# A change to a kernel

A Trainium2 kernel in raw Bass. Each change is traced through the code before it is run; then its result is given, and at the end why.

## The inputs

From the reference program:

~~~python
D_MODEL = 1024
BATCH = 1
SEQ = 256
DEPTH = 2
CHUNK = 64
N_A_LAYERS = DEPTH // 2
N_B_LAYERS = DEPTH - N_A_LAYERS
HEAD_DIM = 64
MIX_WIDTH = D_MODEL
MEM_HEADS = 4
MEM_WIDTH = MEM_HEADS * HEAD_DIM
MIXER_WIDTH = MIX_WIDTH - MEM_WIDTH
POOL_WINDOWS = (2, 4, 8, 16)
POOL_GROUPS = len(POOL_WINDOWS)
POOL_GROUP_WIDTH = MIXER_WIDTH // POOL_GROUPS
ATTN_HEADS = MIXER_WIDTH // HEAD_DIM
KV_HEADS = 4
GQA_GROUP = ATTN_HEADS // KV_HEADS
WINDOW = 128
WINDOW_CHUNKS = WINDOW // CHUNK
ROT_DIM = HEAD_DIM // 4
ROPE_THETA = 500000.0
D_FF = ((8 * D_MODEL // 3 + 127) // 128) * 128
N_MEM = 256
EPS = 1e-6
NEG_INF = -1e30
kernel_name = 'hybrid_pool_swa_sink_yoco_encoder'
_drawn_inputs = setup_inputs
def setup_inputs(seed: int = 0) -> dict:
    key = jax.random.key(seed)
    ks = jax.random.split(key, 26)
    def nrm(k, shape, fan_in):
        return jax.random.normal(k, shape, jnp.float32) * (fan_in ** -0.5)
    def gain(k, shape):
        return 1.0 + 0.05 * jax.random.normal(k, shape, jnp.float32)
    start = jax.random.randint(ks[2], (BATCH, 1), 0, 4096, dtype=jnp.int32) * CHUNK
    positions = (start + jnp.arange(SEQ, dtype=jnp.int32)[None, :]).astype(jnp.int32)
    return {
        'x': jax.random.normal(ks[0], (BATCH, SEQ, D_MODEL), jnp.float32),
        'mem': jax.random.normal(ks[1], (BATCH, N_MEM, D_MODEL), jnp.float32),
        'positions': positions,
        'ffn1_norm': gain(ks[3], (DEPTH, D_MODEL)),
        'ffn1_w_gate_up': nrm(ks[4], (DEPTH, D_MODEL, 2 * D_FF), D_MODEL),
        'ffn1_w_down': nrm(ks[5], (DEPTH, D_FF, D_MODEL), D_FF),
        'mix_norm': gain(ks[6], (DEPTH, D_MODEL)),
        'w_in': nrm(ks[7], (DEPTH, D_MODEL, MIX_WIDTH), D_MODEL),
        'w_out': nrm(ks[8], (DEPTH, MIX_WIDTH, D_MODEL), MIX_WIDTH),
        'pool_w': nrm(ks[9], (N_A_LAYERS, POOL_GROUPS, POOL_GROUP_WIDTH, POOL_GROUP_WIDTH), POOL_GROUP_WIDTH),
        'pool_scale': gain(ks[10], (N_A_LAYERS, MIXER_WIDTH)),
        'attn_q_norm': gain(ks[11], (N_B_LAYERS, HEAD_DIM)),
        'attn_sinks': 0.5 * jax.random.normal(ks[12], (N_B_LAYERS, ATTN_HEADS), jnp.float32),
        'kv_norm': gain(ks[13], (D_MODEL,)),
        'w_kv': nrm(ks[14], (D_MODEL, 2 * KV_HEADS * HEAD_DIM), D_MODEL),
        'k_norm': gain(ks[15], (HEAD_DIM,)),
        'mem_norm': gain(ks[16], (DEPTH, D_MODEL)),
        'w_mem_kv': nrm(ks[17], (DEPTH, D_MODEL, 2 * MEM_WIDTH), D_MODEL),
        'mem_q_norm': gain(ks[18], (DEPTH, HEAD_DIM)),
        'mem_k_norm': gain(ks[19], (DEPTH, HEAD_DIM)),
        'ffn2_norm': gain(ks[20], (DEPTH, D_MODEL)),
        'ffn2_w_gate_up': nrm(ks[21], (DEPTH, D_MODEL, 2 * D_FF), D_MODEL),
        'ffn2_w_down': nrm(ks[22], (DEPTH, D_FF, D_MODEL), D_FF),
    }
def setup_inputs(seed=0):
    import zlib
    import numpy as np
    out = dict(_drawn_inputs(seed))
    spreads = {}
    factors = {'attn_q_norm': 8.0,
     'attn_sinks': 8.0,
     'kv_norm': 7.912,
     'k_norm': 8.0,
     'mem_norm': 8.0,
     'mem_q_norm': 8.0,
     'mem_k_norm': 8.0}
    for name, (base, spread) in spreads.items():
        noise = np.random.default_rng([zlib.crc32(name.encode()), seed]).standard_normal(out[name].shape)
        drawn = base * np.exp(spread * noise) if base else spread * noise
        out[name] = __import__('jax').numpy.asarray(drawn.astype(out[name].dtype))
    for name, factor in factors.items():
        out[name] = (out[name] * factor).astype(out[name].dtype)
    return out
~~~

## The kernel

This version passes the check below. Parts that the changes do not touch are left out, as marked.

~~~python
from contextlib import ExitStack
import numpy as np
import concourse.bass as bass
from concourse import mybir
F32 = mybir.dt.float32
F32R = mybir.dt.float32r
I32 = mybir.dt.int32
ALU = mybir.AluOpType
ACT = mybir.ActivationFunctionType
AX = mybir.AxisListType
P = 128
D = 1024
S = 256
NT = S // P
KC = D // P
# ... lines 16 to 18 left out
HD = 64
MIXER = 768
NHA = MIXER // HD
KVH = 4
GQA = NHA // KVH
MEMH = 4
GROUPS = 4
GW = MIXER // GROUPS
GC = GW // 2
WINDOWS = (2, 4, 8, 16)
CHUNK = 64
ROT = HD // 4
RH = ROT // 2
EPS = 1e-6
# ... lines 33 to 39 stand in the diff
TR_BANK = 6
PT_BANK = 4
O_BANK = 6
def two_pi_parts():
    a = np.floor(2 * np.pi * 2 ** 9) / 2 ** 9
    b = np.floor((2 * np.pi - a) * 2 ** 22) / 2 ** 22
    return float(a), float(b), float(2 * np.pi - a - b)
STAGES = [("ffn0", 0), ("mkv0", 2), ("z0", 4), ("out0", 4), ("ffn1", 0), ("kv", 2),
          ("ffn2", 0), ("mkv1", 2), ("z1", 4), ("out1", 4), ("ffn3", 0)]
def weight_slots():
# ... lines 50 to 52 left out
    for name, n in STAGES:
        if n == 0:
            a, b, c = (base % SLOTS, (base + 1) % SLOTS, (base + 2) % SLOTS)
            units[name, "gate"] = [(a, used[a]), (b, used[b])]
            units[name, "down"] = (c, used[c])
            units[name, "end"] = (a, used[a] + STEPS)
            units[name, 0], units[name, 1] = units[name, "gate"]
# ... lines 60 to 70 left out
UNIT = weight_slots()
FOLLOWING = {name: after for (name, _), (after, _) in zip(STAGES, STAGES[1:] + [(None, 0)])}
GAIN_ROWS = [("ffn1_norm", 0, 2), ("mem_norm", 2, 2), ("mix_norm", 4, 2), ("ffn2_norm", 6, 2), ("kv_norm", 8, 1)]
GAINS = 9
FIRST_GAINS = 2
WEIGHT_GAIN = {"mkv0": 2, "mkv1": 3}
SPLIT_GAIN = {"H0": 0, "H45": 1, "H2": 4, "H7": 5, "H3": 6, "H8": 7, "K45": 8}
SUMS = ["H0", "M", "H2", "H3", "H45", "H7", "H8"]
TURNS = ["H0", "M", "H2", "Y0", "H3", "H45", "H7", "Y1", "H8"]
SCALES = ["H0", "H2", "H3", "K45", "H45", "H7", "H8"]
# ... lines 81 to 85 left out
HEADTS = [("mk0", 0, 6, 0), ("mq0", 0, 0, 1), ("k1", 0, 6, 2), ("mk1", 0, 4, 3),
# ... lines 87 to 93 left out
def shape_constants():
    ident = np.eye(P, dtype=np.float32)
# ... lines 96 to 115 left out
def encoder_kernel(nc, a, out):
    with ExitStack() as ctx:
        def sb(name, shape, dt=F32):
            return ctx.enter_context(nc.sbuf_tensor(name, shape, dt))
        def sem(name):
            return ctx.enter_context(nc.semaphore(name))
        ps = ctx.enter_context(nc.psum_tensor("ps", [P, 8, 512], F32))
# ... lines 123 to 127 left out
        ycat = sb("ycat", [P, NT, D])
        tr_hi = {n: sb(f"{n}T_hi", [P, KC, S], F32R) for n in ("main", "side", "y")}
        tr_lo = {n: sb(f"{n}T_lo", [P, KC, S], F32R) for n in ("main", "side", "y")}
# ... lines 131 to 152 left out
        ident = sb("ident", [P, P])
# ... lines 154 to 176 left out
        gain_col = sb("gain_col", [P, GAINS * KC])
        x_landed = [[sem(f"x_landed{t}{b}") for b in range(2)] for t in range(NT)]
        mem_landed = sem("mem_landed")
        consts_landed = sem("consts_landed")
        ident_landed = sem("ident_landed")
        gains_landed = [sem(f"gains_landed{g}") for g in range(2)]
# ... lines 183 to 188 stand in the diff
        hi_ready = [sem(f"hi_ready{s}") for s in range(SLOTS)]
        lo_ready = [sem(f"lo_ready{s}") for s in range(SLOTS)]
        weights_used = [sem(f"weights_used{s}") for s in range(SLOTS)]
        row_summed = sem("row_summed")
        row_scaled = sem("row_scaled")
        turned = [[sem(f"turned{t}{b}") for b in range(2)] for t in range(NT)]
        scaled = [[sem(f"scaled{t}{b}") for b in range(2)] for t in range(NT)]
        split_hi = [[sem(f"split_hi{t}{b}") for b in range(2)] for t in range(NT)]
        split_lo = [[sem(f"split_lo{t}{b}") for b in range(2)] for t in range(NT)]
# ... lines 198 to 244 left out
        SUM_STAGES = ["ffn0", "out0", "ffn1", "ffn2", "out1", "ffn3"]
        SUM_BASE = [0, 3, 5, 8, 11, 13]
        def sum_of(eng, r, t, b):
# ... lines 248 to 253 left out
            elif t == 0:
                eng.wait_ge(sum_done, SUM_BASE[r] + b + 1)
            else:
                all_used(eng, UNIT[name, 2 * b + 1])
        def half(w, b):
            return w[:, 2 * b:2 * b + 2, :]
        def split_no(name):
# ... lines 261 to 268 stand in the diff
            c = SUMS.index(name) * NT + t
            return row_rs[:, c:c + 1]
        def row_scaled_no(name, t):
            return SUMS.index(name) * NT + t + 1
        def head_view(name):
            src = {"mk": mkv_sb[:, :, 0:MEMH * HD], "k": kv_sb[:, :, 0:KVH * HD],
                   "mq": z[:, :, MIXER:D], "qa": z[:, :, 0:8 * HD], "qm": z[:, :, 8 * HD:D]}[name[:-1]]
            return src.rearrange("p t (n d) -> p t n d", d=HD)
        def turn_bank(name, t, b):
            return TR_BANK + 1 if name == "M" else SUM_BANK + 2 * t + b
        def turned_view(name, t, b):
            return ps[:, turn_bank(name, t, b), :].rearrange("p (k t) -> p k t", k=4)
        def score_view(r):
            kind, t, h0, nh, width = ROUNDS[r]
            flat = ps[:, 2 * (r % 2):2 * (r % 2) + 2, :].rearrange("p b n -> p (b n)")
            return flat[:, 0:nh * width].rearrange("p (n k) -> p n k", n=nh)
        def scale_view(r):
            kind, t, h0, nh, width = ROUNDS[r]
            if r < LAYER_ROUNDS[0][1]:
                return head_rs[:, HEADNORMS.index("mq0"), t * MEMH:(t + 1) * MEMH]
            if kind == "mem":
                return head_rs[:, HEADNORMS.index("qm1"), 8 * t + 4:8 * t + 8]
            return head_rs[:, HEADNORMS.index("qa1" if h0 == 0 else "qm1"), 8 * t:8 * t + nh]
# ... lines 292 to 297 stand in the diff
            w_gu = {f"ffn{f}": a[n][l].rearrange("(k p) (j f) -> p k j f", p=P, j=2) for f, (n, l) in
                    enumerate((("ffn1_w_gate_up", 0), ("ffn2_w_gate_up", 0), ("ffn1_w_gate_up", 1), ("ffn2_w_gate_up", 1)))}
            w_dn = {f"ffn{f}": a[n][l].rearrange("(c p) d -> p c d", p=P) for f, (n, l) in
                    enumerate((("ffn1_w_down", 0), ("ffn2_w_down", 0), ("ffn1_w_down", 1), ("ffn2_w_down", 1)))}
            dense = {"mkv0": a["w_mem_kv"][0], "mkv1": a["w_mem_kv"][1], "kv": a["w_kv"], "z0": a["w_in"][0],
                     "z1": a["w_in"][1], "out0": a["w_out"][0], "out1": a["w_out"][1]}
            def load(unit, b, parts, turn=0):
                s, c = unit
                if not isinstance(turn, int) or c + turn > 0:
                    sp.wait_ge(lo_ready[s], (c + turn) * 2 + (b - 1))
                for dst, src in parts:
                    sp.dma_start(dst, src).then_inc(raw_landed[s][b], 16)
            def load_gate_up(name, i):
                for j in range(2):
                    unit = UNIT[name, "gate"][j]
# ... lines 313 to 316 left out
            def load_down(name, i, unit=None):
                turn = i if unit is None else 0
                unit = UNIT[name, "down"] if unit is None else unit
                for b in range(2):
                    load(unit, b, [(half(w_raw[unit[0]], b)[:, n, :],
                                    w_dn[name][:, bass.ds(i * 2 + b, 1), n * 512:(n + 1) * 512].rearrange("p c d -> p (c d)"))
                                   for n in range(2)], turn)
            def load_dense(name, m):
                w = dense[name].rearrange("(k p) n -> p k n", p=P)
                n, j = m // 2, m % 2
                for b in range(2):
                    load(UNIT[name, m], b, [(w_raw[UNIT[name, m][0]][:, kk, :],
                                             w[:, 4 * j + kk, n * 512:(n + 1) * 512]) for kk in (2 * b, 2 * b + 1)])
# ... lines 330 to 332 left out
                else:
                    load_dense(name, 0)
                    load_dense(name, 1)
# ... lines 336 to 362 stand in the diff
                    load_down(name, STEPS - 1, UNIT[name, "end"])
                    if FOLLOWING[name] is not None:
                        first_two(FOLLOWING[name])
# ... lines 366 to 370 left out
            for t in range(NT):
                for b in range(2):
                    sp.wait_ge(h_ready[t][b], 6)
                    sp.dma_start(out_dram[:, t, b * 512:(b + 1) * 512],
                                 h[:, t, b * 512:(b + 1) * 512]).then_inc(out_landed, 16)
            sp.wait_ge(out_landed, 16 * 2 * NT)
        @block.gpsimd
        def _(pool):
            step = [0]
            def link(ins):
                step[0] += 1
                ins.then_inc(pool_step, 1)
# ... lines 383 to 424 left out
            for name, first, n in GAIN_ROWS[1:]:
                src = a[name].rearrange("l (k p) -> (l k) p", p=P) if n == 2 else a[name].rearrange("(k p) -> k p", p=P)
                row = (first - FIRST_GAINS) * KC
                pool.dma_start(gain_rows[1][row:row + n * KC, :], src).then_inc(gains_landed[1], 16)
            assert len(small) == SMALL_LOADS
            for i, (dst, src) in enumerate(small):
                pool.wait_ge(gu_done, 3 + i // 2)
                pool.dma_start(dst, src).then_inc(consts_landed, 16)
# ... lines 433 to 445 left out
        def _(act):
            def high(stage, unit, j, halves=(0, 1), turn=0):
                s, c = unit
                landings = 32 if s == UNIT["ffn0", "down"][0] else 0
                for b in halves:
                    act.wait_ge(raw_landed[s][b], (c + turn) * 32 + landings)
                    if not isinstance(turn, int) or c + turn > 0:
                        act.wait_ge(weights_used[s], (c + turn) * 2 + (b - 1))
                    if stage not in WEIGHT_GAIN:
                        ins = nc.scalar.copy(half(w_hi[s], b), half(w_raw[s], b))
                    else:
                        for kk in (2 * b, 2 * b + 1):
                            g = WEIGHT_GAIN[stage] * KC + 4 * j + kk
                            ins = nc.scalar.activation(w_hi[s][:, kk, :], w_raw[s][:, kk, :], ACT.Copy,
                                                       scale=gain_col[:, g:g + 1])
                    ins.then_inc(hi_ready[s], 1)
            def high_first(k):
                s, _ = UNIT["ffn0", k // 4]
                act.wait_ge(first_landed[k], 16)
                nc.scalar.copy(w_hi[s][:, k % 4, :], w_raw[s][:, k % 4, :]).then_inc(hi_ready[s] if k % 2 else first_hi, 1)
            def high_unit(name, m, halves=(0, 1)):
                high(name, UNIT[name, m], m % 2, halves)
            def row_sum(name, t):
                src = ycat if name == "M" else h
                c = SUMS.index(name) * NT + t
                if name == "M":
                    act.wait_ge(mem_landed, 16)
                elif name == "H0":
                    act.wait_ge(x_landed[t][0], 16)
                    act.wait_ge(x_landed[t][1], 16)
# ... lines 476 to 478 left out
                if c > 0:
                    act.wait_ge(row_summed, c)
                nc.scalar.activation(squares, src[:, t, :], ACT.Square,
# ... lines 482 to 488 stand in the diff
                    src = turned_view(name, t, b)
                nc.scalar.copy(tr_hi[SPLIT_INTO.get(name, "main")][:, 4 * b:4 * b + 4, t * P:(t + 1) * P],
                               src).then_inc(split_hi[t][b], 1)
            def silu(f, c, t, norm):
                s, used = UNIT[f"ffn{f}", "gate"][1]
# ... lines 494 to 499 left out
                nc.scalar.activation(silu_g[:, t, :], ps[:, GU_BANK + t, 0:FB], ACT.Silu,
                                     scale=row_scale(norm, t)).then_inc(silu_ready, 1)
            def actT_high(e):
# ... lines 503 to 508 stand in the diff
                e0 = f * STEPS
                def step(c, first=False, mem=False):
# ... lines 511 to 518 stand in the diff
                        split("M", 0, 0)
                    if not first or f > 0:
                        high(name, gate[0], 0, turn=c + 1)
                    silu(f, c, 1, norm)
                    if mem:
                        split("M", 0, 1)
                    high(name, gate[1], 1, turn=c + 1)
                    if mem:
                        act.wait_ge(gains_turned, 2)
                        nc.scalar.copy(gain_col[:, FIRST_GAINS * KC:GAINS * KC],
                                       ps[:, TR_BANK, 0:(GAINS - FIRST_GAINS) * KC]).then_inc(gains_ready, 1)
# ... lines 530 to 533 left out
                step(0, first=True)
                step(1, mem=f == 0)
# ... lines 536 to 540 left out
                high(name, UNIT[name, "down"], None, turn=last - 1)
# ... lines 542 to 548 left out
                nc.scalar.copy(endT_hi[:, :, :, :].rearrange("p c t n -> p (c t n)"),
                               ps[:, TR_BANK + 1, :]).then_inc(actT_hi_ready, 1)
# ... lines 551 to 559 left out
            def head_copy(y):
                name, part, bank, g = HEADTS[y]
                dst = {"mk0": mkT, "mk1": mkT, "k1": kT, "mq0": mqT, ("qm1", 1): mqT}.get(name if part == 0 else (name, part))
                first = 4 * part + (8 if name == "qm1" else 0)
                dst = qT[:, first:first + 4, :] if dst is None else dst[:, :, :]
# ... lines 565 to 568 left out
                nc.scalar.activation(dst.rearrange("p n t -> p (n t)"),
                                     ps[0:HD, bank:bank + 2, :].rearrange("p b n -> p (b n)"), ACT.Copy,
                                     scale=head_gain_col[:, g:g + 1]).then_inc(headT_ready, 1)
            def z_copy(l, n, t):
# ... lines 573 to 576 left out
                nc.scalar.activation(z[:, t, n * 512:(n + 1) * 512], ps[:, SUM_BANK + 2 * t + n, :], ACT.Copy,
                                     scale=row_scale(norm, t)).then_inc(z_ready, 1)
            def table_of_exp():
                nc.scalar.activation(table_scratch[:, :], table_scratch[:, :], ACT.Exp)
            def exponentials(r):
# ... lines 582 to 588 left out
                for n in range(nh):
                    ins = nc.scalar.activation(probs_view(r)[:, n, :], score_view(r)[:, n, :], ACT.Exp,
                                               bias=neg_max[:, r % 2, n:n + 1], scale=scale_view(r)[:, n:n + 1],
                                               accum_out=den[:, r % 2, n:n + 1])
                    if n % (nh // 2) == nh // 2 - 1:
                        ins.then_inc(probs_ready, 1)
            def attention(l):
                r0, r1 = LAYER_ROUNDS[l]
                exponentials(r0)
                if l == 1:
                    head_copy(6)
                    head_copy(7)
                for r in range(r0 + 1, r1):
# ... lines 602 to 621 stand in the diff
            row_sum("H0", 1)
            def sines():
                act.wait_ge(angle_ready, 1)
                nc.scalar.activation(rope[:, 6, :, :], rope[:, 4, :, :], ACT.Sin)
# ... lines 626 to 640 left out
            ffn(0, "H0", "H2")
# ... lines 642 to 652 left out
            for c in range(4):
                act.wait_ge(pooled_done, c + 1)
                both = ps[0:GC, GU_BANK + c, :].rearrange("p (c t n) -> p c t n", c=2, t=NT)
                for t in range(NT):
                    nc.scalar.copy(pooledT[t][:, 2 * c:2 * c + 2, :], both[:, :, t, :]).then_inc(pooled_ready, 1)
# ... lines 658 to 688 left out
        def _(dve):
            step_count = [0]
            def link(ins):
                step_count[0] += 1
                ins.then_inc(dve_step, 1)
                dve.wait_ge(dve_step, step_count[0])
            def low(stage, unit, j, halves=(0, 1), turn=0):
                s, c = unit
                for b in halves:
                    dve.wait_ge(hi_ready[s], (c + turn) * 2 + (b + 1))
                    if stage not in WEIGHT_GAIN:
                        ins = nc.vector.tensor_tensor(half(w_lo[s], b), half(w_raw[s], b), half(w_hi[s], b).bitcast(F32),
                                                      ALU.subtract)
                    else:
                        for kk in (2 * b, 2 * b + 1):
                            g = WEIGHT_GAIN[stage] * KC + 4 * j + kk
                            ins = nc.vector.scalar_tensor_tensor(
                                out=w_lo[s][:, kk, :], in0=w_raw[s][:, kk, :], scalar=gain_col[:, g:g + 1],
                                in1=w_hi[s][:, kk, :].bitcast(F32), op0=ALU.mult, op1=ALU.subtract)
                    ins.then_inc(lo_ready[s], 1)
            def low_first(k):
                s, _ = UNIT["ffn0", k // 4]
                if k % 2:
                    dve.wait_ge(hi_ready[s], k % 4 // 2 + 1)
                else:
                    dve.wait_ge(first_hi, k // 2 + 1)
                nc.vector.tensor_tensor(w_lo[s][:, k % 4, :], w_raw[s][:, k % 4, :], w_hi[s][:, k % 4, :].bitcast(F32),
                                        ALU.subtract).then_inc(lo_ready[s] if k % 2 else first_lo, 1)
            def low_unit(name, m, halves=(0, 1)):
                low(name, UNIT[name, m], m % 2, halves)
            def scale(name, t, b):
                g = SPLIT_GAIN[name] * KC + 4 * b
                dve.wait_ge(turned[t][b], turn_no(name))
                if name == "H45":
                    dve.wait_ge(split_lo[t][b], split_no("K45"))
                    dve.wait_ge(split_hi[t][b], split_no("K45"))
                nc.vector.tensor_tensor(scaled_view(t, b), turned_view(name, t, b),
                                        gain_col[:, g:g + 4].unsqueeze(2).to_broadcast([P, 4, P]),
                                        ALU.mult).then_inc(scaled[t][b], 1)
            def split(name, t, b):
                dest = SPLIT_INTO.get(name, "main")
                hi = tr_hi[dest][:, 4 * b:4 * b + 4, t * P:(t + 1) * P]
                lo = tr_lo[dest][:, 4 * b:4 * b + 4, t * P:(t + 1) * P]
# ... lines 732 to 737 stand in the diff
            def gated(f, c, t, norm, turned_before):
                dve.wait_ge(silu_ready, (f * STEPS + c) * 2 + (t + 1))
                if turned_before is not None:
                    dve.wait_ge(act_turned, turned_before)
                if isinstance(c, int) and c == 0:
                    dve.wait_ge(row_scaled, row_scaled_no(norm, t))
                nc.vector.scalar_tensor_tensor(out=act_f[:, t, :], in0=ps[:, GU_BANK + t, FB:2 * FB],
                                               scalar=row_scale(norm, t), in1=silu_g[:, t, :],
                                               op0=ALU.mult, op1=ALU.mult).then_inc(act_ready, 1)
            def actT_low(e):
                dve.wait_ge(actT_hi_ready, e + 1)
                nc.vector.tensor_tensor(actT_lo[:, :, :, :].rearrange("p c t n -> p (c t n)"), ps[:, TR_BANK, :],
                                        actT_hi[:, :, :, :].rearrange("p c t n -> p (c t n)").bitcast(F32),
                                        ALU.subtract).then_inc(actT_lo_ready, 1)
            def residual(r, weight, t, b):
                sum_of(dve, r, t, b)
                part = h[:, t, b * 512:(b + 1) * 512]
                nc.vector.scalar_tensor_tensor(out=part, in0=ps[:, SUM_BANK + 2 * t + b, :], scalar=weight, in1=part,
                                               op0=ALU.mult, op1=ALU.add).then_inc(h_ready[t][b], 1)
            def ffn(f, norm, after, behind=None):
                name = f"ffn{f}"
                gate = UNIT[name, "gate"]
                r = SUM_STAGES.index(name)
                e0 = f * STEPS
                def step(c, first=False, mem=False):
# ... lines 763 to 770 stand in the diff
                        split("M", 0, 0)
                    if not first or f > 0:
                        low(name, gate[0], 0, turn=c + 1)
                    gated(f, c, 1, norm, None)
                    if mem:
                        split("M", 0, 1)
                    low(name, gate[1], 1, turn=c + 1)
                    if mem:
                        split("M", 1, 0)
                        split("M", 1, 1)
                step(0, first=True)
                step(1, mem=f == 0)
# ... lines 783 to 787 left out
                low(name, UNIT[name, "down"], None, turn=last - 1)
                gated(f, last, 0, norm, e0 + last)
                actT_low(e0 + last - 1)
                low(name, UNIT[name, "end"], None)
# ... lines 792 to 795 left out
                nc.vector.tensor_tensor(endT_lo[:, :, :, :].rearrange("p c t n -> p (c t n)"), ps[:, TR_BANK + 1, :],
                                        endT_hi[:, :, :, :].rearrange("p c t n -> p (c t n)").bitcast(F32),
                                        ALU.subtract).then_inc(actT_lo_ready, 1)
# ... lines 799 to 817 left out
            def kv_copy(dst, done, ready, base, name, norm, t):
                product_done(dve, t, done, base // NT + 1, UNIT[name, 1])
                dve.wait_ge(row_scaled, row_scaled_no(norm, t))
                nc.vector.tensor_scalar(dst[:, t, :], ps[:, GU_BANK + t, :], row_scale(norm, t), None,
                                        ALU.mult).then_inc(ready, 1)
            def head_norm(name):
# ... lines 824 to 831 left out
                if name[:-1] in ("mk", "k"):
                    dve.wait_ge(head_scaled, x + 1)
                    ins = nc.vector.tensor_tensor(v, v, rs, ALU.mult)
                    if name[:-1] == "mk":
                        ins.then_inc(head_ready, 1)
# ... lines 837 to 854 left out
            def rope_tables():
                dve.wait_ge(consts_landed, 16 * SMALL_LOADS)
                pos, ang, whole, part, to_cos, to_sin = (rope[:, i, :, :] for i in range(6))
# ... lines 858 to 878 left out
            def maxima(r):
# ... lines 880 to 886 left out
                if kind == "band":
# ... lines 888 to 891 left out
                    nc.vector.tensor_scalar(neg, mx, -1.0, None, ALU.mult).then_inc(max_ready, 1)
                else:
                    nc.vector.scalar_tensor_tensor(out=neg, in0=mx, scalar=-1.0, in1=scale_view(r), op0=ALU.mult,
                                                   op1=ALU.mult).then_inc(max_ready, 1)
            def probs_copy(r):
# ... lines 897 to 900 left out
                part = nh * width // 2
                for b in range(2):
                    dve.wait_ge(probs_turned, 2 * r + b + 1)
                    nc.vector.tensor_copy(pT[:, b * part:(b + 1) * part], ps[:, PT_BANK + b, 0:part]).then_inc(pT_ready, 1)
# ... lines 905 to 908 left out
            def output(r):
# ... lines 910 to 912 left out
                nc.vector.tensor_tensor(
                    ycat[:, t, base:base + nh * HD].rearrange("p (n d) -> p n d", d=HD),
                    ps[:, O_BANK + r % 2, 0:nh * HD].rearrange("p (n d) -> p n d", d=HD),
                    den[:, r % 2, 0:nh].unsqueeze(2).to_broadcast([P, nh, HD]), ALU.mult).then_inc(o_ready, 1)
# ... lines 917 to 930 left out
            def split_out(name, l, after):
                r = SUM_STAGES.index(f"out{l}")
# ... lines 933 to 942 left out
                low_unit(name, 1, (0,))
                scaled_split(after, 0, 1)
                low_unit(name, 1, (1,))
# ... lines 946 to 965 stand in the diff
            low_unit("z0", 0)
            mkv0 = (mkv_sb, mkv_done, mkv_ready, 0, "mkv0", "M")
            kv_copy(*mkv0, 0)
# ... lines 969 to 978 left out
            def pool_output(t):
                for g in range(GROUPS):
                    dve.wait_ge(pool_y_done, t + 1)
                    nc.vector.scalar_tensor_tensor(
                        out=ycat[:, t, g * GW:(g + 1) * GW],
                        in0=ps[:, GU_BANK + 2 * t + g // 2, (g % 2) * GW:(g % 2 + 1) * GW],
                        scalar=inv_count[:, t, g:g + 1], in1=pool_scale[:, g * GW:(g + 1) * GW],
                        op0=ALU.mult, op1=ALU.mult).then_inc(pool_y_ready, 1)
# ... lines 987 to 1026 left out
            split_out("ffn3", 1, "H8")
            ffn(3, "H8", None)
        @block.tensor
        def _(pe):
            def turn(name, src, t, b):
# ... lines 1032 to 1037 stand in the diff
                    pe.wait_ge(x_landed[t][b], 16)
                else:
                    pe.wait_ge(h_ready[t][b], STEP_OF[name])
                turn(name, h, t, b)
            def turn_mem(t, b):
                if (t, b) == (0, 0):
                    pe.wait_ge(mem_landed, 16)
                else:
                    last = 2 * t + b - 1
                    pe.wait_ge(split_lo[last // 2][last % 2], split_no("M"))
                turn("M", ycat, t, b)
# ... lines 1049 to 1055 stand in the diff
                        pe.wait_ge(lo_ready[s], kk // 2 + 1)
                    else:
                        pe.wait_ge(first_lo, k // 2 + 1)
                mm = three(ps[:, GU_BANK + t, :], tr_hi["main"][:, k, t * P:(t + 1) * P], tr_lo["main"][:, k, t * P:(t + 1) * P],
                           w_hi[s][:, kk, :], w_lo[s][:, kk, :], k == 0, k == KC - 1)
                if t == 1 and kk % 2 == 1:
                    mm.then_inc(weights_used[s], 1)
                if t == 0 and k == KC - 1:
                    mm.then_inc(gu_done, 1)
# ... lines 1065 to 1076 stand in the diff
                    first_piece(k - 1, 1)
                first_piece(KC - 1, 1)
            def three(dst, x_hi, x_lo, wh, wl, start, stop):
                pe.matmul(dst, x_hi, wh, start=start, stop=False)
                pe.matmul(dst, x_hi, wl, start=False, stop=False)
                return pe.matmul(dst, x_lo, wh, start=False, stop=stop)
            def product(units, turn, t, dst, src, split_name, wait_src, hook=None):
                for k in range(KC):
                    s, c = units[k // 4]
                    kk = k % 4
                    if hook is not None:
                        hook(k)
                    if wait_src and kk == 0:
                        pe.wait_ge(split_lo[t][k // 4], split_no(split_name))
                    if t == 0 and kk % 2 == 0:
                        pe.wait_ge(lo_ready[s], (c + turn) * 2 + (kk // 2 + 1))
                    mm = three(dst, tr_hi[src][:, k, t * P:(t + 1) * P], tr_lo[src][:, k, t * P:(t + 1) * P],
                               w_hi[s][:, kk, :], w_lo[s][:, kk, :], k == 0, k == KC - 1)
                    if t == NT - 1 and kk % 2 == 1:
                        mm.then_inc(weights_used[s], 1)
                return mm
            def projection(name, src, split_name, bank, done, n, t, hook=None):
                units = (UNIT[name, 2 * n], UNIT[name, 2 * n + 1])
                mm = product(units, 0, t, ps[:, bank(t, n), :], src, split_name, n == 0 or name.startswith("out"), hook)
                if t == 0:
                    mm.then_inc(done, 1)
# ... lines 1103 to 1109 left out
            def ffn(f, norm, after, first_hook=None):
                name = f"ffn{f}"
                gate = UNIT[name, "gate"]
                c0 = f * STEPS
                def gate_up(c, t, first=False, hook=None):
                    if not first or f > 0:
                        pe.wait_ge(act_ready, (c0 + c) * 2 + (t - 1))
                    mm = product(gate, c, t, ps[:, GU_BANK + t, :], "main", norm, first, hook)
                    if t == 0:
                        mm.then_inc(gu_done, 1)
                def turn_act(c, bank):
                    pe.wait_ge(act_ready, (c0 + c) * 2 + 2)
                    for fc in range(2):
                        for t in range(NT):
                            mm = pe.transpose(ps[:, bank, (fc * NT + t) * P:(fc * NT + t + 1) * P],
                                              act_f[:, t, fc * P:(fc + 1) * P], ident[:, :])
                    mm.then_inc(act_turned, 1)
                def down(c, fc, first=False):
# ... lines 1128 to 1131 left out
                    for t in range(NT):
# ... lines 1133 to 1135 left out
                        dst = [ps[:, SUM_BANK + 2 * t + n, :] for n in range(2)]
# ... lines 1137 to 1140 left out
                        for n in range(2):
                            mm = pe.matmul(dst[n], xl, wh[n], start=False, stop=False)
                    mm.then_inc(weights_used[s], 1)
                def end_bank(t, n):
                    s, used = UNIT[name, "end"]
                    for fc in range(2):
                        if (t, n) == (0, 0):
                            pe.wait_ge(lo_ready[s], used * 2 + (fc + 1))
                        mm = three(ps[:, SUM_BANK + 2 * t + n, :], endT_hi[:, fc, t, :], endT_lo[:, fc, t, :],
                                   w_hi[s][:, 2 * fc + n, :], w_lo[s][:, 2 * fc + n, :], False, fc == 1)
                        if (t, n) == (1, 1):
                            mm.then_inc(weights_used[s], 1)
                    if (t, n) != (1, 1):
                        mm.then_inc(sum_done, 1)
# ... lines 1155 to 1171 left out
                if f == 0:
                    turn_mem(1, 0)
                    pe.wait_ge(gains_landed[1], 16 * (len(GAIN_ROWS) - 1))
                    pe.transpose(ps[:, TR_BANK, 0:(GAINS - FIRST_GAINS) * KC], gain_rows[1],
                                 ident[0:(GAINS - FIRST_GAINS) * KC, 0:(GAINS - FIRST_GAINS) * KC]).then_inc(gains_turned, 1)
# ... lines 1177 to 1204 left out
            def turn_heads(y):
# ... lines 1206 to 1209 left out
                else:
                    pe.wait_ge(head_ready, HEADREADY.index(name) + 1)
# ... lines 1212 to 1217 left out
                mm.then_inc(head_turned, 1)
            def scores(r):
# ... lines 1220 to 1227 left out
                for n in range(nh):
# ... lines 1229 to 1234 left out
                    else:
                        pe.matmul(dst[0:CHUNK, n, 0:CHUNK], q[:, P:P + CHUNK], k[:, P:P + CHUNK], start=True, stop=True)
                        pe.matmul(dst[0:CHUNK, n, CHUNK:P], q[:, P:P + CHUNK], k[:, CHUNK:P], start=True, stop=True)
                        mm = pe.matmul(dst[CHUNK:P, n, :], q[:, P + CHUNK:S], k[:, P:S], start=True, stop=True)
                mm.then_inc(score_done, 1)
            def turn_probs(r):
                kind, t, h0, nh, width = ROUNDS[r]
                blocks = nh * width // P // 2
                for b in range(2):
# ... lines 1244 to 1246 left out
                    for j in range(blocks):
                        c = (b * blocks + j) * P
                        mm = pe.transpose(ps[:, PT_BANK + b, j * P:(j + 1) * P], probs[:, r % 2, c:c + P], ident[:, :])
                    mm.then_inc(probs_turned, 1)
            def values(r):
# ... lines 1252 to 1254 left out
                for n in range(nh):
                    if n % (nh // 2) == 0:
                        pe.wait_ge(pT_ready, 2 * r + n // (nh // 2) + 1)
                    dst = ps[:, O_BANK + r % 2, n * HD:(n + 1) * HD]
                    if kind == "mem":
                        v = mkv_sb[:, :, 256 + n * HD:256 + (n + 1) * HD]
                        for b in range(2):
                            j = (2 * n + b) * P
                            mm = pe.matmul(dst, pT[:, j:j + P], v[:, b, :], start=(b == 0), stop=(b == 1))
# ... lines 1264 to 1266 left out
                    if t == 0:
                        mm = pe.matmul(dst, pT[:, n * P:(n + 1) * P], v, start=True, stop=True)
                    else:
                        pe.matmul(dst[0:CHUNK, :], pT[:, n * P:n * P + CHUNK], v_mixed[:, g:g + HD], start=True, stop=True)
                        mm = pe.matmul(dst[CHUNK:P, :], pT[:, n * P + CHUNK:(n + 1) * P], v, start=True, stop=True)
                mm.then_inc(o_done, 1)
# ... lines 1273 to 1291 left out
            def pooled(c0, c1):
                for c in range(c0, c1):
                    dst = ps[0:GC, GU_BANK + c // 2, (c % 2) * S:(c % 2 + 1) * S]
                    cols = slice(c * GC, (c + 1) * GC)
                    pe.matmul(dst, z[:, 0, cols], band0[:, c // 2, :], start=True, stop=False)
                    mm = pe.matmul(dst[:, P:S], z[:, 1, cols], band1[:, c // 2, :], start=False, stop=True)
                    if c % 2 == 1:
                        mm.then_inc(pooled_done, 1)
            def pool_products(tiles):
                pe.wait_ge(pooled_ready, 4 * NT)
                for t in tiles:
                    for g in range(GROUPS):
                        dst = ps[:, GU_BANK + 2 * t + g // 2, (g % 2) * GW:(g % 2 + 1) * GW]
                        for c in range(2):
                            mm = pe.matmul(dst, pooledT[t][:, 2 * g + c, :], pool_w[:, g, c, :],
                                           start=(c == 0), stop=(c == 1))
                    mm.then_inc(pool_y_done, 1)
# ... lines 1309 to 1312 left out
            def out_projection(l, after):
# ... lines 1314 to 1317 left out
                def second_bank(k):
                    if k == 1:
                        turn_h(after, 1, 0)
                    elif k == 3:
# ... lines 1322 to 1332 left out
            def keep_warm(n):
                for _ in range(n):
                    pe.matmul(ps[:, GU_BANK, :], warm[:, 0:P], warm[:, :], start=True, stop=True)
            keep_warm(WARM_PRODUCTS[0])
            pe.wait_ge(ident_landed, 16)
            pe.wait_ge(gains_landed[0], 16)
            pe.transpose(ps[:, TR_BANK, 0:FIRST_GAINS * KC], gain_rows[0],
                         ident[0:FIRST_GAINS * KC, 0:FIRST_GAINS * KC]).then_inc(gains_turned, 1)
# ... lines 1341 to 1347 stand in the diff
            projection(*mkv0, 1)
            z0 = ("z0", "main", "H2", to_sum, z_done)
            projection(*z0, 0, 0)
# ... lines 1351 to 1419 left out
~~~

## The check

Each version is built for the chip and then run in the instruction-level simulator with its race detector on. The run must end, and the outputs must be finite and agree with the reference within bounds. A version can fail by a data race, a semaphore race, a deadlock, NaN or inf, wrong values, a read of memory that it has not written, or a refusal by the build. The simulator fills memory that was never written with NaN and refuses most reads of bytes that still belong to an earlier tile.

## Change 1, to the kernel above

~~~diff
--- before.py
+++ after.py
@@ -33,7 +33,8 @@
 NEG_INF = -1e30
 SM_SCALE = HD ** -0.5
 SLOTS = 3
-WARM_PRODUCTS = (7, 5, 4)
+WARM_PRODUCTS = (7, 3)
+GAINED = (1, 0)
 MAGIC = 1.5 * 2.0 ** 23
 SUM_BANK = 0
 GU_BANK = 4
@@ -183,6 +184,10 @@
         gains_turned = sem("gains_turned")
         gains_ready = sem("gains_ready")
         first_landed = [sem(f"first_landed{k}") for k in range(KC)]
+        first_turned = sem("first_turned")
+        first_scaled = sem("first_scaled")
+        first_x_hi = sem("first_x_hi")
+        first_x_lo = sem("first_x_lo")
         first_hi = sem("first_hi")
         first_lo = sem("first_lo")
         raw_landed = [[sem(f"raw_landed{s}{b}") for b in range(2)] for s in range(SLOTS)]
@@ -261,8 +266,13 @@
             return SPLITS.index(name) + 1
         def turn_no(name):
             return TURNS.index("H45" if name == "K45" else name) + 1
-        def scale_no(name):
-            return SCALES.index(name) + 1
+        def scale_no(name, t, b):
+            return SCALES.index(name) + 1 - (b == 0)
+        def first_two_chunks(part):
+            k = 2 * part
+            return (ps[:, turn_bank("H0", 0, 0), k * P:(k + 2) * P].rearrange("p (k t) -> p k t", k=2),
+                    scaled_view(0, 0)[:, k:k + 2, :], tr_hi["main"][:, k:k + 2, 0:P], tr_lo["main"][:, k:k + 2, 0:P],
+                    gain_col[:, SPLIT_GAIN["H0"] * KC + k:SPLIT_GAIN["H0"] * KC + k + 2])
         def scaled_view(t, b):
             return z[:, t, b * 512:(b + 1) * 512].rearrange("p (k t) -> p k t", k=4)
         def row_scale(name, t):
@@ -292,6 +302,7 @@
         def probs_view(r):
             kind, t, h0, nh, width = ROUNDS[r]
             return probs[:, r % 2, 0:nh * width].rearrange("p (n k) -> p n k", n=nh)
+        x_dram = a["x"][0].rearrange("(t p) d -> p t d", p=P)
         block = ctx.enter_context(nc.Block())
         @block.sync
         def _(sp):
@@ -336,27 +347,15 @@
             def load_first(k):
                 sp.dma_start(w_raw[UNIT["ffn0", k // 4][0]][:, k % 4, :].rearrange("p (j f) -> p j f", j=2),
                              w_gu["ffn0"][:, k, :, 0:FB]).then_inc(first_landed[k], 16)
-            def load_x(t, b):
-                x_dram = a["x"][0].rearrange("(t p) d -> p t d", p=P)
-                sp.dma_start(h[:, t, b * 512:(b + 1) * 512],
-                             x_dram[:, t, b * 512:(b + 1) * 512]).then_inc(x_landed[t][b], 16)
-            load_x(0, 0)
-            load_first(0)
-            load_first(1)
-            load_x(1, 0)
-            load_first(2)
-            load_first(3)
-            load_x(0, 1)
-            load_first(4)
-            load_x(1, 1)
-            load_first(5)
-            load_first(6)
-            load_first(7)
-            sp.dma_start(ycat[:, :, :], a["mem"][0].rearrange("(t p) d -> p t d", p=P)).then_inc(mem_landed, 16)
+            sp.dma_start(h[:, 0, 0:512], x_dram[:, 0, 0:512]).then_inc(x_landed[0][0], 16)
+            for k in range(KC):
+                load_first(k)
             for name, n in STAGES:
                 if n == 0:
                     load_gate_up(name, 1)
                     load_down(name, 0)
+                    if name == "ffn0":
+                        sp.dma_start(ycat[:, :, :], a["mem"][0].rearrange("(t p) d -> p t d", p=P)).then_inc(mem_landed, 16)
                     with sp.Fori(2, STEPS) as i:
                         load_gate_up(name, i)
                         load_down(name, i - 1)
@@ -482,7 +481,7 @@
                                      accum_out=row_ss[:, c:c + 1]).then_inc(row_summed, 1)
             def split(name, t, b):
                 if name in SCALES:
-                    act.wait_ge(scaled[t][b], scale_no(name))
+                    act.wait_ge(scaled[t][b], scale_no(name, t, b))
                     src = scaled_view(t, b)
                 else:
                     act.wait_ge(turned[t][b], turn_no(name))
@@ -503,6 +502,18 @@
                 act.wait_ge(act_turned, e + 1)
                 nc.scalar.copy(actT_hi[:, :, :, :].rearrange("p c t n -> p (c t n)"),
                                ps[:, TR_BANK, :]).then_inc(actT_hi_ready, 1)
+            def split_first(part):
+                act.wait_ge(first_scaled, part + 1)
+                nc.scalar.copy(first_two_chunks(part)[2], first_two_chunks(part)[1]).then_inc(
+                    first_x_hi if part == 0 else split_hi[0][0], 1)
+            def split_gained():
+                t, b = GAINED
+                act.wait_ge(turned[t][b], turn_no("H0"))
+                for k in range(4):
+                    g = SPLIT_GAIN["H0"] * KC + 4 * b + k
+                    ins = nc.scalar.activation(tr_hi["main"][:, 4 * b + k, t * P:(t + 1) * P], turned_view("H0", t, b)[:, k, :],
+                                               ACT.Copy, scale=gain_col[:, g:g + 1])
+                ins.then_inc(split_hi[t][b], 1)
             def ffn(f, norm, after, behind=None):
                 name = f"ffn{f}"
                 gate = UNIT[name, "gate"]
@@ -511,8 +522,10 @@
                     if not first:
                         high(name, UNIT[name, "down"], None, turn=c - 1)
                     if first and f == 0:
-                        high(name, gate[0], 0, turn=c + 1)
+                        high(name, gate[0], 0, (0,), turn=c + 1)
                     silu(f, c, 0, norm)
+                    if first and f == 0:
+                        high(name, gate[0], 0, (1,), turn=c + 1)
                     if not first:
                         actT_high(e0 + c - 1)
                     if mem:
@@ -602,20 +615,24 @@
                     exponentials(r)
             act.dma_start(ident[:, :], a["c_ident"]).then_inc(ident_landed, 16)
             act.dma_start(gain_rows[0], a["ffn1_norm"].rearrange("l (k p) -> (l k) p", p=P)).then_inc(gains_landed[0], 16)
+            for t, b in ((1, 0), (0, 1), (1, 1)):
+                act.dma_start(h[:, t, b * 512:(b + 1) * 512],
+                              x_dram[:, t, b * 512:(b + 1) * 512]).then_inc(x_landed[t][b], 16)
             act.wait_ge(ones_ready, 1)
             nc.scalar.activation(table_scratch[:, :], table_scratch[:, :], ACT.Silu)
             act.wait_ge(gains_turned, 1)
             nc.scalar.copy(gain_col[:, 0:FIRST_GAINS * KC], ps[:, TR_BANK, 0:FIRST_GAINS * KC]).then_inc(gains_ready, 1)
             high_first(0)
-            split("H0", 0, 0)
+            split_first(0)
             high_first(1)
-            split("H0", 1, 0)
+            split_gained()
+            split_first(1)
             high_first(2)
             high_first(3)
+            high_first(4)
             split("H0", 0, 1)
-            high_first(4)
+            high_first(5)
             split("H0", 1, 1)
-            high_first(5)
             high_first(6)
             high_first(7)
             row_sum("H0", 0)
@@ -732,6 +749,33 @@
                 dve.wait_ge(split_hi[t][b], split_no(name))
                 nc.vector.tensor_tensor(lo, scaled_view(t, b) if name in SCALES else turned_view(name, t, b),
                                         hi.bitcast(F32), ALU.subtract).then_inc(split_lo[t][b], 1)
+            def scale_first(part):
+                src, dst, _, _, gain = first_two_chunks(part)
+                if part == 0:
+                    dve.wait_ge(first_turned, 1)
+                else:
+                    dve.wait_ge(turned[0][0], turn_no("H0"))
+                nc.vector.tensor_tensor(dst, src, gain.unsqueeze(2).to_broadcast([P, 2, P]),
+                                        ALU.mult).then_inc(first_scaled, 1)
+            def split_first(part):
+                _, src, hi, lo, _ = first_two_chunks(part)
+                if part == 0:
+                    dve.wait_ge(first_x_hi, 1)
+                else:
+                    dve.wait_ge(split_hi[0][0], split_no("H0"))
+                nc.vector.tensor_tensor(lo, src, hi.bitcast(F32), ALU.subtract).then_inc(
+                    first_x_lo if part == 0 else split_lo[0][0], 1)
+            def split_gained():
+                t, b = GAINED
+                dve.wait_ge(split_hi[t][b], split_no("H0"))
+                for k in range(4):
+                    g = SPLIT_GAIN["H0"] * KC + 4 * b + k
+                    cols = slice(t * P, (t + 1) * P)
+                    ins = nc.vector.scalar_tensor_tensor(
+                        out=tr_lo["main"][:, 4 * b + k, cols], in0=turned_view("H0", t, b)[:, k, :],
+                        scalar=gain_col[:, g:g + 1], in1=tr_hi["main"][:, 4 * b + k, cols].bitcast(F32),
+                        op0=ALU.mult, op1=ALU.subtract)
+                ins.then_inc(split_lo[t][b], 1)
             def scaled_split(name, t, b):
                 scale(name, t, b)
                 split(name, t, b)
@@ -763,8 +807,10 @@
                     if not first:
                         low(name, UNIT[name, "down"], None, turn=c - 1)
                     if first and f == 0:
-                        low(name, gate[0], 0, turn=c + 1)
+                        low(name, gate[0], 0, (0,), turn=c + 1)
                     gated(f, c, 0, norm, None if first else e0 + c)
+                    if first and f == 0:
+                        low(name, gate[0], 0, (1,), turn=c + 1)
                     if not first:
                         actT_low(e0 + c - 1)
                     if mem:
@@ -946,20 +992,21 @@
                 residual(r, 1.0, 1, 1)
                 scaled_split(after, 1, 1)
             dve.wait_ge(gains_ready, 1)
-            scale("H0", 0, 0)
+            scale_first(0)
+            scale_first(1)
             low_first(0)
-            split("H0", 0, 0)
+            split_first(0)
             low_first(1)
-            scale("H0", 1, 0)
+            split_gained()
+            split_first(1)
             low_first(2)
-            split("H0", 1, 0)
             low_first(3)
             scale("H0", 0, 1)
+            low_first(4)
+            split("H0", 0, 1)
             scale("H0", 1, 1)
-            split("H0", 0, 1)
-            low_first(4)
+            low_first(5)
             split("H0", 1, 1)
-            low_first(5)
             low_first(6)
             low_first(7)
             ffn(0, "H0", "H2")
@@ -1032,6 +1079,8 @@
                 for k in range(4):
                     c = (4 * b + k) * P
                     mm = pe.transpose(ps[:, turn_bank(name, t, b), k * P:(k + 1) * P], src[:, t, c:c + P], ident[:, :])
+                    if (name, t, b, k) == ("H0", 0, 0, 1):
+                        mm.then_inc(first_turned, 1)
                 mm.then_inc(turned[t][b], 1)
             def turn_h(name, t, b):
                 if name == "H0":
@@ -1049,7 +1098,9 @@
             def first_piece(k, t):
                 s, _ = UNIT["ffn0", k // 4]
                 kk = k % 4
-                if kk == 0:
+                if (k, t) == (0, 0):
+                    pe.wait_ge(first_x_lo, 1)
+                elif kk == 0 or (k, t) == (2, 0):
                     pe.wait_ge(split_lo[t][k // 4], split_no("H0"))
                 if t == 0:
                     if k % 2:
@@ -1065,12 +1116,12 @@
             def first_step():
                 first_piece(0, 0)
                 first_piece(1, 0)
+                first_piece(0, 1)
+                first_piece(1, 1)
                 turn_h("H0", 0, 1)
                 first_piece(2, 0)
-                first_piece(0, 1)
+                first_piece(3, 0)
                 turn_h("H0", 1, 1)
-                first_piece(3, 0)
-                first_piece(1, 1)
                 first_piece(2, 1)
                 for k in range(4, KC):
                     first_piece(k, 0)
@@ -1341,7 +1392,6 @@
             turn_h("H0", 0, 0)
             keep_warm(WARM_PRODUCTS[1])
             turn_h("H0", 1, 0)
-            keep_warm(WARM_PRODUCTS[2])
             ffn(0, "H0", "H2")
             mkv0 = ("mkv0", "side", "M", to_gu, mkv_done, 0)
             projection(*mkv0, 0, late_tile("H2"))
~~~

### Trace

1. The diff, in order.
- `WARM_PRODUCTS` loses an entry; `GAINED = (1, 0)`. Semaphores `first_turned`, `first_scaled`, `first_x_hi`, `first_x_lo` are new.
- `scale_no` gains t, b. `first_two_chunks(part)` views bank 0, `z`, `tr_hi`/`tr_lo` and `gain_col`, two chunks at a time. `x_dram` moves out.
- SP: one x quarter, then eight `load_first`, with `mem` loaded after `load_down(name, 0)`. The other x quarters go to the ACT queue.
- ACT: `split_first`, `split_gained`, `high` cut into halves around `silu`, and a new prologue order. DVE: the mirror of this.
- PE: an increment after the transpose with k == 1 of ("H0", 0, 0), new waits in `first_piece`, a new order in `first_step`, and one `keep_warm` gone.

2. Scale counts. `scaled[t][b]` formerly rose once for H0 in every quarter. Now `scale_first` raises `first_scaled`, `split_gained` raises nothing in `scaled`, and only (0,1) and (1,1) call `scale("H0", ...)`. For H2, `SCALES.index` is 1: `scale_no` gives 1 for b = 0 and 2 for b = 1. For H8 (index 6) it gives 6 and 7. The counts fit for both t.

3. Split counts. `split_first(1)` raises `split_hi[0][0]` and `split_lo[0][0]` to 1; `split_gained` raises `split_hi[1][0]` and `split_lo[1][0]` to 1. Part 0 uses its own semaphores. Each quarter still counts one for H0, so later `split_no` values hold.

4. Does ACT read `gain_col` in `split_gained` before its own copy lands? The copy carries `gains_ready`. DVE waits for that before `scale_first(0)`, which raises `first_scaled`, and ACT waits `first_scaled` >= 1 in `split_first(0)` before `split_gained`. The chain through DVE orders the write and the pointer read.

5. DVE reads its own `z` in `split_first(0)`. It waits `first_x_hi`, which ACT raises after waiting `first_scaled` >= 1. Part 1 goes through `split_hi[0][0]`, raised after `first_scaled` >= 2. Both are ordered. The operands are legal: ACT and DVE read fp32 PSUM, and outputs go to SBUF.

6. PE reads of x. `first_piece(0, 0)` waits `first_x_lo`, covering chunks 0 and 1. (2, 0) waits `split_lo[0][0]` >= 1, covering chunks 2 and 3. (0, 1) waits `split_lo[1][0]` >= 1, covering all four chunks of t = 1. For k = 4, kk == 0 waits on `split_lo[t][1]`. For weights, each k is met first with t = 0, where the low part is awaited: (1,0) precedes (1,1), and (3,0) precedes the loop that runs (3,1). `weights_used` still rises at k = 1, 3, 5, 7.

7. Deadlock in the prologue? PE turns (0,0), then (1,0), then runs (0,0), needing `first_lo` 1 and `first_x_lo`. DVE reaches them after `scale_first(1)`, which needs only `turned[0][0]`, and ACT's `high_first(0)` and `split_first(0)`. `split_gained` needs turn (1,0), already issued. DVE `scale("H0", 0, 1)` needs the turn behind `first_piece(1, 1)`, whose inputs are `low_first(1)` and `split_gained`, both earlier on DVE. `low_first(4)` needs ACT's `high_first(4)`, placed before the ACT split of (0,1). The turn of (1,1) stands behind (3,0), needing `low_first(3)`, also earlier. No cycle.

8. The halves around `silu`. Half 1 of `gate[0]` waits `weights_used` of 2, raised by `first_piece(3, 1)`, independent of `silu`. The DVE half follows the ACT half. The slot's counts keep the order 0 then 1.

9. Does the `mem` load move cause a cycle? `load_gate_up("ffn0", 1)` waits `lo_ready` of 1 and 2 on the gate slots, fed by `low_first`, which waits on nothing from `mem`. The placement of `row_sum("M", ...)` is not printed; a cycle is not shown. The x quarters moved to ACT keep one increment of 16 each, and their readers wait on them.

10. `turn("H0", h, 0, 0)` in PSUM. `turn_bank("H0", 0, 0)` is `SUM_BANK` + 0 = 0. The four transposes write bank 0, columns 0:128, 128:256, 256:384 and 384:512. The new line raises `first_turned` after k = 1, then PE issues k = 2 and k = 3 with no wait. DVE runs `dve.wait_ge(first_turned, 1)` and reads `ps[:, 0, 0:256]`. Is there anything between that read and the last two transposes? `gains_ready` comes from `gains_turned`, before the turn; `turned[0][0]` is awaited only for part 1. So nothing orders PE's writes at columns 256:512 against the DVE read at 0:256. All are on partitions 0 to 127, thus all four quadrants of one bank.

11. Do disjoint columns save it? The Trainium skill's PSUM page says a TensorE write and a VectorE read in one bank × quadrant at once collide whether bytes coincide or not, and asks for guarding by bank. The printed readers otherwise follow that: `turned` after all four transposes, `probs_turned` once per bank `PT_BANK + b`, `pooled_done` only at c % 2 == 1 when the bank is full. Here the increment fires mid-bank with two transposes queued directly behind, and DVE normally has `gains_ready` already, so overlap is likely as well as permitted.

12. Other bank reads: `split_gained` reads bank 2 after `turned[1][0]`, and PE then writes banks 4, 5, 1 and 3; DVE's read follows ACT's through `split_hi[1][0]`. `scale_first(1)` waits for the full bank.

13. Weighing: counts, dataflow and progress hold. The one fault met is the DVE read of bank 0 beside PE's k = 2 and 3 transposes, at the very start of the kernel. The forecast is a PSUM bank conflict; the remaining doubt is whether the detector counts disjoint columns of one bank.

Verdict before the run: it fails with a data race (chance of passing: 24 in 100).

### Result

The version failed with a data race.

~~~text
PsumBankConflict: PSUM bank conflict (core 0): DVE READ(ps) and the earlier PE WRITE(ps) both use PSUM bank 0, partitions 0-31, and nothing orders them: the earlier instruction is PE instruction #12 and engine DVE is only synchronized with PE instructions through #10.
Prior Instruction I-2827 :  PE Matmult out=[dt.float32@ps_set+384:[[4096, 128], [1, 128]]] in=[dt.float32@ident_set:[[128, 128], [1, 128]], dt.float32@h_set+384:[[2048, 128], [1, 128]]] start_tensor_calc=True stop_tensor_calc=True is_transpose=True tile_size=(128, 128) tile_position=(0, 0)  update:S[turned00]++1
Current Instruction I-1789 : DVE TensorTensor wait:S[first_turned]>=1 out=[dt.float32@z_set:[[2048, 128], [1, 256]]] in=[dt.float32@ps_set:[[4096, 128], [1, 256]], dt.float32@gain_col_set:[[72, 128], [1, 2], [0, 128]]] op=AluOpType.mult  update:S[first_scaled]++1
~~~

## Trying a fix

Steps 10 and 11 found it: PE #12 is the k == 3 transpose, `first_turned` orders DVE only through #10 (k == 1), and both use bank 0. Moving chunks 0 and 1 to idle bank `TR_BANK + 1` keeps the early increment; waiting for `turned[0][0]` would lose it.

~~~diff
--- before.py
+++ after.py
@@ -271,5 +271,5 @@
         def first_two_chunks(part):
             k = 2 * part
-            return (ps[:, turn_bank("H0", 0, 0), k * P:(k + 2) * P].rearrange("p (k t) -> p k t", k=2),
+            return (ps[:, turn_bank("H0", 0, 0, k), k * P:(k + 2) * P].rearrange("p (k t) -> p k t", k=2),
                     scaled_view(0, 0)[:, k:k + 2, :], tr_hi["main"][:, k:k + 2, 0:P], tr_lo["main"][:, k:k + 2, 0:P],
                     gain_col[:, SPLIT_GAIN["H0"] * KC + k:SPLIT_GAIN["H0"] * KC + k + 2])
@@ -285,6 +285,7 @@
                    "mq": z[:, :, MIXER:D], "qa": z[:, :, 0:8 * HD], "qm": z[:, :, 8 * HD:D]}[name[:-1]]
             return src.rearrange("p t (n d) -> p t n d", d=HD)
-        def turn_bank(name, t, b):
-            return TR_BANK + 1 if name == "M" else SUM_BANK + 2 * t + b
+        def turn_bank(name, t, b, k=2):
+            early = (name, t, b) == ("H0", 0, 0) and k < 2
+            return TR_BANK + 1 if name == "M" or early else SUM_BANK + 2 * t + b
         def turned_view(name, t, b):
             return ps[:, turn_bank(name, t, b), :].rearrange("p (k t) -> p k t", k=4)
@@ -1079,5 +1080,5 @@
                 for k in range(4):
                     c = (4 * b + k) * P
-                    mm = pe.transpose(ps[:, turn_bank(name, t, b), k * P:(k + 1) * P], src[:, t, c:c + P], ident[:, :])
+                    mm = pe.transpose(ps[:, turn_bank(name, t, b, k), k * P:(k + 1) * P], src[:, t, c:c + P], ident[:, :])
                     if (name, t, b, k) == ("H0", 0, 0, 1):
                         mm.then_inc(first_turned, 1)
~~~

DVE reads chunks 0 and 1 from bank 7 while PE writes chunks 2 and 3 in bank 0, which is read only after `turned[0][0]`. The later use of bank 7 for "M" follows `first_piece(0, 0)`, whose wait on `first_x_lo` covers the DVE read. No count changes. What remains is a left-out early use of bank 7, or a second fault in the new prologue order; neither appears in the printed lines. Chance of passing: 85 in 100.

The patched version passed the check.

The pass confirms that the split over two banks leaves no conflict the checker finds and that the counts and the prologue order hold; the patched version was not run on a chip. That `TR_BANK + 1` is idle so early rested partly on left-out lines. The patch cures the fault: no wait was added and the early start on chunks 0 and 1 stays. It gives up no overlap, and occupies one more bank briefly.

## Why change 1 failed

The rule that decides is the bank rule of the Trainium skill's PSUM page: an engine's read and a TensorE write are kept apart by bank and 32-partition quadrant, not by column. Before the change, `scale("H0", 0, 0)` waited for `turned[0][0]`, raised after all four transposes, so none of that turn's writes to the bank was left.

A run on the chip can go wrong when the accesses overlap: the page reports `PSUM_COLLISION`, status 1004, and wrong data for the reader, at disjoint columns too. How often they would overlap in this kernel was not measured.

The trace in hindsight. The forecast was right. Step 10 decided it, by finding the transposes k = 2 and 3 unordered against the read; step 11 supplied the bank rule. The words in step 11 that DVE "normally has `gains_ready` already" are a guess about timing, and the fault does not need them. Step 9 rested on left-out lines for the place of `row_sum("M", ...)`; the pass of the patched version shows that the moved `mem` load closes no cycle. The failing run settles the doubt in step 13: the checker does count disjoint columns of one bank.

To carry over. When a semaphore is moved to the middle of a run of transposes so that a reader can start early, check whether the remaining writes go to the same PSUM bank and 32-partition quadrant as the read; separate columns do not separate them.
